# A change to a kernel

A Trainium2 kernel in Tile. Each change is traced through the code before it is run; then its result is given, and at the end why.

## The inputs

From the reference program:

~~~python
D_MODEL = 1024
BATCH = 1
SEQ = 512
DEPTH = 1
MEM_LEN = 256
GDN_DK = 128
GDN_DV = 128
GDN_HEADS = D_MODEL // GDN_DV
GDN_CONV = 4
GDN_CHUNK = 64
NSA_DH = 128
NSA_HEADS = D_MODEL // NSA_DH
NSA_KV_HEADS = 2
CMP_BLOCK = 32
CMP_STRIDE = 16
CMP_HIDDEN = 256
SEL_BLOCK = 64
SEL_TOPK = 8
WINDOW = 256
NSA_QBLOCK = 64
ROPE_THETA = 10000.0
XA_HEADS = 4
XA_DH = D_MODEL // XA_HEADS
N_GROUPS = 4
EXPERTS_PER_GROUP = 8
N_EXPERTS = N_GROUPS * EXPERTS_PER_GROUP
TOPK_IN_GROUP = 2
D_FF_EXPERT = D_MODEL // 4
DN_ALPHA = (2.0 * DEPTH) ** 0.25
DN_BETA = (8.0 * DEPTH) ** -0.25
LN_EPS = 1e-5
RMS_EPS = 1e-6
IN_WIDTH = sum(IN_SPLITS)
kernel_name = "hybrid_gdn_nsa_memxattn_hmoe_deepnorm"
~~~

The reference program's inputs, by name, type and shape:

~~~text
x: float32 [1, 512, 1024]
mem: float32 [1, 256, 1024]
positions: int32 [1, 512]
w_in: float32 [1, 1024, 8744]
gdn_conv_w: float32 [1, 4, 3072]
gdn_a_log: float32 [1, 8]
gdn_dt_bias: float32 [1, 8]
gdn_norm_w: float32 [1, 128]
cmp_pe: float32 [1, 2, 32, 128]
cmp_w1: float32 [1, 2, 4096, 256]
cmp_b1: float32 [1, 2, 256]
cmp_w2: float32 [1, 2, 256, 128]
w_out: float32 [1, 1024, 1024]
ln1_g: float32 [1, 1024]
ln1_b: float32 [1, 1024]
xa_wq: float32 [1, 1024, 1024]
xa_wkv: float32 [1, 1024, 2048]
xa_wo: float32 [1, 1024, 1024]
ln2_g: float32 [1, 1024]
ln2_b: float32 [1, 1024]
moe_w_group: float32 [1, 1024, 4]
moe_b_group: float32 [1, 4]
moe_w_expert: float32 [1, 1024, 32]
moe_b_expert: float32 [1, 32]
moe_w_gate: float32 [1, 32, 1024, 256]
moe_w_up: float32 [1, 32, 1024, 256]
moe_w_down: float32 [1, 32, 256, 1024]
ln3_g: float32 [1, 1024]
ln3_b: float32 [1, 1024]
~~~

## The kernel

This version passes the check below. Parts that the changes do not touch are left out, as marked.

~~~python
import math
from contextlib import ExitStack
import numpy as np
import concourse.bass as bass
import concourse.bacc as bacc
import concourse.tile as tile
from concourse import mybir
from concourse.bass_utils import run_bass_kernel_spmd
import concourse._compat as _compat
def _warn_once_fixed(msg, *args, **kwargs):
    pass
_compat.warn_once_per_call_stack = _warn_once_fixed
_compat.log.warn_once_per_call_stack = _warn_once_fixed
FT = mybir.dt.float32
FR = mybir.dt.float32r
BF = mybir.dt.bfloat16
I32 = mybir.dt.int32
U32 = mybir.dt.uint32
AF = mybir.ActivationFunctionType
OP = mybir.AluOpType
AX = mybir.AxisListType
PSUM = bass.MemoryType.PSUM
S, D, M = 512, 1024, 256
NT = S // 128
KD = D // 128
H = 8
CONV_CH = 3072
G_Q, G_K, G_V, G_Z, G_B = 0, 1024, 2048, 3072, 4096
N_Q, C_K, C_V, S_K, S_V, W_K, W_V, N_G, M_G = 4112, 5136, 5392, 5648, 5904, 6160, 6416, 6672, 6696
NBLK = 31
WB = 260
ALPHA = 2.0 ** 0.25
LN_EPS = 1e-5
RMS_EPS = 1e-6
NEG = -1e30
SC = 128.0 ** -0.5
XSC = 256.0 ** -0.5
NE = 32
CAP = 64
# ... lines 40 to 69 left out
def body(tc, I, O, dbg=None):
    nc = tc.nc
    ctx = ExitStack()
    with ctx:
        _body(ctx, tc, nc, I, O, dbg or {})
def _body(ctx, tc, nc, I, O, dbg):
    V, A, T, G = nc.vector, nc.scalar, nc.tensor, nc.gpsimd
    cst = ctx.enter_context(tc.tile_pool(name="cst", bufs=1))
    sml = ctx.enter_context(tc.tile_pool(name="sml", bufs=2))
    wk = ctx.enter_context(tc.tile_pool(name="wk", bufs=2))
    big = ctx.enter_context(tc.tile_pool(name="big", bufs=1))
    ps = ctx.enter_context(tc.tile_pool(name="ps", bufs=2, space=PSUM))
    early = ExitStack()
    ep = early.enter_context(tc.tile_pool(name="ep", bufs=1))
    dr = ctx.enter_context(tc.tile_pool(name="dr", bufs=2, space=bass.MemoryType.DRAM))
    def sub(i):
        return {k: v[0] for k, v in I.items() if k in i}
    def dump(name, ap):
        if name in dbg:
            nc.sync.dma_start(dbg[name], ap)
    cs = cst.tile([128, C_END - 512], FT, name="cs")
    nc.scalar.dma_start(cs, I["cst"][:, 512:])
    rowb = ep.tile([128, 2, H], FT, name="rowb")
# ... lines 93 to 95 left out
    U = cs[:, C_U - 512:C_U - 384]
# ... lines 97 to 99 left out
    def B8(shape, dt=FT):
        return big.tile(shape, dt, name="b8", bufs=NB8)
    def t512(shape, dt=FT):
        return wk.tile(shape, dt, name="t512", bufs=6)
    def pair():
        return [B8([128, 2, D]) for _ in range(2)]
    def rows_of(pr):
        return lambda t: pr[t // 2][:, t % 2]
    def load_rows(dst, src):
        nc.sync.dma_start(dst, src.rearrange("(t p) d -> p t d", p=128))
    def split(hi, lo, src, eng=V):
        A.activation(hi, src, AF.Copy)
        eng.tensor_tensor(lo, src, hi.bitcast(FT), op=OP.subtract)
    def load_w(src, c0, n, eng=V, loads=1, splits=1):
        raw = B8([128, KD, WB])
        for k in pieces(loads):
            nc.sync.dma_start(raw[:, k, :n], src[128 * k.start:128 * k.stop, c0:c0 + n].rearrange("(k p) c -> p k c", p=128))
        hi = B8([128, KD, WB], FR)
        lo = B8([128, KD, WB], FR)
        for k in pieces(splits):
            split(hi[:, k, :n], lo[:, k, :n], raw[:, k, :n], eng)
        return hi, lo
    def pieces(m):
        return [slice(KD // m * i, KD // m * (i + 1)) for i in range(m)]
# ... lines 124 to 128 left out
    bfm = ep.tile([128, 5, 128], BF, name="bfm")
# ... lines 130 to 134 left out
    ones = cst.tile([128, 128], FT, name="ones")
# ... lines 136 to 139 left out
    def dense(blocks, cur=None):
        load = lambda b: load_w(*b[1:4], eng=G if b[0] in POOL_PARTS else V, splits=SPL.get(b[0], 1))
        cur = cur or load(blocks[0])
        for j, b in enumerate(blocks):
            nxt = load(blocks[j + 1]) if j + 1 < len(blocks) else None
            yield from b[4](*cur)
            yield b[0]
            cur = nxt
    class Weave:
        def __init__(self, gen):
            self.gen, self.done = gen, set()
        def fill(self, us, limit=None):
            while us > 0 and self.gen is not None and limit not in self.done:
                try:
                    x = next(self.gen)
                except StopIteration:
                    self.gen = None
                    return
                if isinstance(x, str):
                    self.done.add(x)
                else:
                    us -= x
        def until(self, label):
            self.fill(1e9, label)
        def chain(self, gen, limit=None):
            for us in gen:
                self.fill(us, limit)
    def mm3(out, wh, wl, xh, xl, first=True, last=True):
        T.matmul(out, wh, xh, start=first, stop=False)
        T.matmul(out, wh, xl, start=False, stop=False)
        T.matmul(out, wl, xh, start=False, stop=last)
    def transposes(dst_psum, srcs):
        for i, s_ in enumerate(srcs):
            T.transpose(dst_psum[:, i * 128:(i + 1) * 128], s_, ident)
    def rsqrt(out, x, tmp):
        V.tensor_scalar(out.bitcast(I32), x.bitcast(I32), -0.5, float(0x5F3759DF), op0=OP.mult, op1=OP.add)
        for _ in range(3):
            V.tensor_tensor(tmp, out, out, op=OP.mult)
            V.scalar_tensor_tensor(tmp, tmp, -0.5, x, op0=OP.mult, op1=OP.mult)
            V.scalar_tensor_tensor(out, tmp, 1.5, out, op0=OP.add, op1=OP.mult)
    def rsqrt1(out, x, xh, tmp):
        V.tensor_scalar(out.bitcast(I32), x.bitcast(I32), -0.5, float(0x5F3759DF), op0=OP.mult, op1=OP.add)
        for _ in range(3):
            V.tensor_scalar(tmp, out, out, xh, op0=OP.mult, op1=OP.mult)
            V.tensor_scalar(out, tmp, 1.5, out, op0=OP.add, op1=OP.mult)
    def to_T(dh, dl, src, n_tok_tiles):
        for k in range(KD):
            p = ps.tile([128, 512], FT, name="tp")
            for t in range(n_tok_tiles):
                T.transpose(p[:, t * 128:(t + 1) * 128], src(t, k), ident)
            n = n_tok_tiles * 128
            split(dh[k // 4][:, k % 4, :n], dl[k // 4][:, k % 4, :n], p[:, :n])
    def parts_T(src):
        sh, sl = ([B8([128, 4, S], FR) for _ in range(2)] for _ in range(2))
        def part(t):
            for q in range(2):
                p = ps.tile([128, 512], FT, name="tp")
                transposes(p, [src(t)[:, (4 * q + i) * 128:(4 * q + i + 1) * 128] for i in range(4)])
                pv = p.rearrange("p (a b) -> p a b", a=4)
                split(sh[q][:, :, t * 128:(t + 1) * 128], sl[q][:, :, t * 128:(t + 1) * 128], pv)
        return sh, sl, part
# ... lines 201 to 203 left out
    ropec = ep.tile([128, S], FT, name="ropec")
    ropes = ep.tile([128, S], FT, name="ropes")
    def before(engine):
        return [i for i in nc.cur_bb.bb.instructions if i.engine == engine][-1]
    def rotary():
# ... lines 209 to 213 left out
        G.tensor_scalar(ang, ang, freq, None, op0=OP.mult)
        MAGIC = 12582912.0
        G.tensor_scalar(rr, ang, 1.0 / (2 * math.pi), MAGIC, op0=OP.mult, op1=OP.add)
        G.tensor_scalar(rr, rr, MAGIC, None, op0=OP.subtract)
# ... lines 218 to 222 left out
    def rotary_sines():
        with tc.issue_after(before(mybir.EngineType.Activation)):
            A.activation(ropec, ropes, AF.Sin, scale=0.5)
            A.activation(ropes, ropes, AF.Sin)
        G.tensor_scalar(ropes, ropes, sgn, None, op0=OP.mult)
        G.tensor_tensor(ropec, ropec, ropec, op=OP.mult)
        G.tensor_scalar(ropec, ropec, -2.0, 1.0, op0=OP.mult, op1=OP.add)
        dump("ropec", ropec)
        dump("ropes", ropes)
    cwn = ep.tile([96, 128], FT, name="cwn")
    nc.gpsimd.dma_start(cwn, I["gdn_conv_w"][0].rearrange("k (c p) -> (k c) p", p=128))
    p = ps.tile([128, 512], FT, name="tp")
    T.transpose(p[:, :96], cwn, ident[:96, :96])
    cw = ep.tile([128, 96], FT, name="cw")
    A.activation(cw, p[:, :96], AF.Copy)
    w_in = I["w_in"][0]
    def proj_tok(hi, lo, n, t, out):
        for k in range(KD):
            yield n * 3 / 2400
            mm3(out, xh[k // 4][:, k % 4, t * 128:(t + 1) * 128], xl[k // 4][:, k % 4, t * 128:(t + 1) * 128],
                hi[:, k, :n], lo[:, k, :n], first=k == 0, last=k == KD - 1)
    def proj_ch(hi, lo, c, out):
        for k in range(KD):
            yield 0.65
            mm3(out, hi[:, k, c * 128:(c + 1) * 128], lo[:, k, c * 128:(c + 1) * 128],
                xh[k // 4][:, k % 4], xl[k // 4][:, k % 4], first=k == 0, last=k == KD - 1)
    nwb = ep.tile([128, 128], FT, name="nwb")
# ... lines 250 to 252 left out
    zl = ep.tile([128, NT, D - 3 * WB], FT, name="zl")
    ab = ep.tile([128, NT, 16], FT, name="ab")
    def z_block(j):
        def emit(hi, lo):
            n = WB if j < 3 else WB - 16
            for t in range(NT):
                p = ps.tile([128, 512], FT, name="mm")
# ... lines 260 to 271 left out
    def z_last():
        for t in range(NT):
            m_ = rows_of(merged)(t)[:, WB * 3:D]
            V.tensor_tensor(m_, m_, zl[:, t], op=OP.mult)
    NH = NT * H
    fl = lambda t: t.rearrange("p a b -> p (a b)")
    ea = ep.tile([128, H], FT, name="ea")
    beta, gx, gp, gs, gu, gg, gcum, gcn, egc, egn, egl, ekd = (
        ep.tile([128, NT, H], FT, name=n)
        for n in ("beta", "gx", "gp", "gs", "gu", "gg", "gcum", "gcn", "egc", "egn", "egl", "ekd"))
    def token_gates():
        A.activation(ea, rowb[:, 0], AF.Exp)
        A.activation(beta, ab[:, :, 0:H], AF.Tanh, scale=0.5)
        V.tensor_scalar(beta, beta, 0.5, 0.5, op0=OP.mult, op1=OP.add)
        V.tensor_tensor(gx, ab[:, :, H:], rowb[:, 1:2, :].to_broadcast([128, NT, H]), op=OP.add)
        V.tensor_scalar(gu, gx, -1.0, None, op0=OP.mult)
        V.tensor_tensor(gu, gu, gx, op=OP.min)
        A.activation(gu, gu, AF.Exp)
        V.tensor_scalar(gs, gu, 2.0, None, op0=OP.add)
        V.reciprocal(gs, gs)
        V.tensor_tensor(gs, gs, gu, op=OP.mult)
        V.tensor_tensor(gu, gs, gs, op=OP.mult)
# ... lines 294 to 297 left out
        V.tensor_tensor(gp, gp, gs, op=OP.mult)
        V.scalar_tensor_tensor(gp, gx, 0.0, gp, op0=OP.max, op1=OP.add)
        V.scalar_tensor_tensor(gg, gp, -1.0, ea[:, None, :].to_broadcast([128, NT, H]), op0=OP.mult, op1=OP.mult)
        p = ps.tile([128, 512], FT, name="tp")
# ... lines 302 to 310 left out
    ng = ep.tile([128, NT, 24], FT, name="ng")
    def m_block(j):
        c0 = N_G + WB * j
        n = min(WB, 8744 - c0)
        def emit(hi, lo):
            for t in range(NT):
                p = ps.tile([128, 512], FT, name="mm")
# ... lines 318 to 335 left out
    def conv_silu(ct, pp, out):
        acc = t512([128, S])
        A.activation(acc, pp, AF.Copy, scale=cw[:, 72 + ct:73 + ct])
        for s_ in (1, 2, 3):
            c_ = 24 * (3 - s_) + ct
            V.scalar_tensor_tensor(acc[:, s_:], pp[:, :S - s_], cw[:, c_:c_ + 1], acc[:, s_:],
                                   op0=OP.mult, op1=OP.add)
        th = t512([128, S])
        A.activation(th, acc, AF.Tanh, scale=0.5)
        V.scalar_tensor_tensor(out, th, 1.0, acc, op0=OP.add, op1=OP.mult)
    sst = ep.tile([128, 2, NT, H], FT, name="sst")
    GD = [{}, {}]
    def gdn_proj(hf, which, j):
        base, ct0 = {"q": (G_Q, 0), "k": (G_K, 8), "v": (G_V, 16)}[which]
        g = GD[hf]
        def emit(hi, lo):
# ... lines 352 to 355 left out
            for c in range(2):
                i = 2 * j + c
                h = 4 * hf + i
                p = ps.tile([128, 512], FT, name="mm")
                yield from proj_ch(hi, lo, c, p)
                ct = ct0 + h
                if which == "v":
                    vt = t512([128, NT, 128])
                else:
                    vt = g[which][:, i]
                conv_silu(ct, p, fl(vt))
                pt = ps.tile([128, 512], FT, name="tp")
                transposes(pt, [vt[:, t] for t in range(NT)])
                if which == "k":
                    A.activation(fl(g["kn"][:, i]), pt, AF.Copy)
                    for t in range(NT):
                        A.activation(sq(), pt[:, t * 128:(t + 1) * 128], AF.Square, accum_out=sst[:, 0, t, h:h + 1])
                else:
                    for t in range(NT):
                        if which == "q":
                            A.activation(sq(), pt[:, t * 128:(t + 1) * 128], AF.Square, accum_out=sst[:, 1, t, h:h + 1])
                        else:
                            A.activation(g["v"][:, i, t], pt[:, t * 128:(t + 1) * 128], AF.Copy,
                                         scale=g["rinv"][:, t, i:i + 1])
        return ("%s%d%d" % (which, hf, j), w_in, base + 512 * hf + 256 * j, 256, emit)
    def sq():
        return wk.tile([128, 128], FT, name="sq")
    def gdn_inverse(hf):
        g = GD[hf]
        kT, kN = g["k"], g["kn"]
        sm = lambda n: sml.tile([128, NT, 4], FT, name=n)
# ... lines 387 to 393 left out
        V.scalar_tensor_tensor(rinv, rinv, 0.5, se, op0=OP.mult, op1=OP.mult)
# ... lines 395 to 398 left out
        for i in range(4):
            pd = ps.tile([128, 512], FT, name="ga", bufs=4)
# ... lines 401 to 407 left out
            pk = ps.tile([128, 512], FT, name="ga", bufs=4)
# ... lines 409 to 421 left out
        XB, XT = B8([128, 4, 16, 32]), B8([128, 4, NT, 128])
# ... lines 423 to 451 left out
        pp = ps.tile([128, 16, 32], FT, name="ga", bufs=4)
# ... lines 453 to 457 left out
        p1 = ps.tile([128, 16, 32], FT, name="ga", bufs=4)
# ... lines 459 to 461 left out
        p2 = ps.tile([128, 16, 32], FT, name="ga", bufs=4)
# ... lines 463 to 465 left out
        V.tensor_tensor(XC, XC, p1, op=OP.add)
        V.tensor_tensor(XTC, XTC, p2, op=OP.add)
# ... lines 468 to 470 left out
        pp = ps.tile([128, 16, 32], FT, name="ga", bufs=4)
# ... lines 472 to 481 left out
        p1 = ps.tile([128, 16, 32], FT, name="ga", bufs=4)
# ... lines 483 to 485 left out
        p2 = ps.tile([128, 16, 32], FT, name="ga", bufs=4)
# ... lines 487 to 492 left out
        for u0 in (0, 8):
            pp = ps.tile([128, 8, 64], FT, name="ga", bufs=4)
# ... lines 495 to 497 left out
            A.activation(pd[64:128], pp[64:128], AF.Copy)
            pbs.append(pd)
            yield 1.0
        for u0 in (0, 8):
            pd = pbs[u0 // 8]
            p2 = ps.tile([128, 8, 64], FT, name="ga", bufs=4)
# ... lines 504 to 511 left out
    def gdn_scan(hf):
        g = GD[hf]
        kT, kN, qT, vN, qk, XT, wpos = (g[n] for n in ("k", "kn", "q", "v", "qk", "xt", "wpos"))
        if not merged:
            merged.extend(pair())
        def qks(t):
            pq = ps.tile([128, 512], FT, name="ga", bufs=4)
            for i in range(4):
                T.matmul(pq[:, i * 128:(i + 1) * 128], kT[:, i, t], qT[:, i, t], start=True, stop=True)
            for i in range(4):
                V.scalar_tensor_tensor(qk[:, i, t], pq[:, i * 128:(i + 1) * 128], wpos[:, t, i:i + 1],
                                       qk[:, i, t], op0=OP.mult, op1=OP.mult)
        St = None
        qks(0)
        for t in range(NT):
            hc = lambda i: slice(4 * hf + i, 4 * hf + i + 1)
            if t:
                pks = ps.tile([128, 512], FT, name="ga", bufs=4)
                for i in range(4):
                    T.matmul(pks[:, i * 128:(i + 1) * 128], kT[:, i, t], St[:, i], start=True, stop=True)
                R = t512([128, 4, 128])
# ... lines 533 to 536 left out
                pq = ps.tile([128, 512], FT, name="ga", bufs=4)
# ... lines 538 to 542 left out
                yield 1.0
            else:
                rr_ = lambda i: vN[:, i, 0]
                o = t512([128, 4, 128])
            pv = ps.tile([128, 512], FT, name="ga", bufs=4)
# ... lines 548 to 554 left out
            if t < NT - 1:
                pS = ps.tile([128, 512], FT, name="ga", bufs=4)
# ... lines 557 to 559 left out
                if t:
                    for i in range(4):
                        V.scalar_tensor_tensor(Sn[:, i], St[:, i], egl[:, t, hc(i)], pS[:, i * 128:(i + 1) * 128],
                                               op0=OP.mult, op1=OP.add)
                else:
                    V.tensor_copy(fl(Sn), pS)
            po = ps.tile([128, 512], FT, name="ga", bufs=4)
            for i in range(4):
                T.matmul(po[:, i * 128:(i + 1) * 128], qk[:, i, t], vn[:, i], start=True, stop=True)
            if t:
                V.tensor_tensor(fl(o), fl(o), po, op=OP.add)
            else:
                V.tensor_copy(fl(o), po)
            so = sml.tile([128, 4], FT, name="so")
            for i in range(4):
                A.activation(sq(), o[:, i], AF.Square, accum_out=so[:, i:i + 1])
            q1, q2, rs_ = (sml.tile([128, 4], FT, name=n) for n in ("q1", "q2", "rs_"))
# ... lines 577 to 580 left out
            for i in range(4):
                h = 4 * hf + i
                V.scalar_tensor_tensor(rows_of(merged)(t)[:, h * 128:(h + 1) * 128], o[:, i], rs_[:, i:i + 1], nwb,
                                       op0=OP.mult, op1=OP.mult)
            if t < NT - 1:
                St = Sn
            yield 1.0
    def rope(out, pp):
        xs = t512([128, S])
        A.activation(xs[0:64], pp[64:128], AF.Copy)
        A.activation(xs[64:128], pp[0:64], AF.Copy)
        V.tensor_tensor(out, pp, ropec, op=OP.mult)
        V.tensor_tensor(xs, xs, ropes, op=OP.mult)
        V.tensor_tensor(out, out, xs, op=OP.add)
    NS = {}
    def nsa_proj(base, j=0):
        def tile_of(n, shape):
            if n not in NS:
                NS[n] = B8(shape)
            return NS[n]
        def emit(hi, lo):
            if base in (S_V, W_V):
                svw = tile_of("svw", [128, NT, 512])
                o = 0 if base == S_V else 256
                for t in range(NT):
                    p = ps.tile([128, 512], FT, name="mm")
# ... lines 607 to 612 left out
            for c in range(2):
                p = ps.tile([128, 512], FT, name="mm")
                yield from proj_ch(hi, lo, c, p)
                if base == C_V:
                    A.activation(dst[:, o + c], p, AF.Copy)
                else:
                    rope(dst[:, o + c], p)
        return ("n%d" % (base + 256 * j), w_in, base + 256 * j, 256, emit)
    def compress():
        ckv = NS['ckv']
        pen = ep.tile([64, 128], FT, name="pen")
        nc.scalar.dma_start(pen, I["cmp_pe"][0].rearrange("j l d -> (j l) d"))
        p = ps.tile([128, 512], FT, name="tp")
        T.transpose(p[:, :64], pen, ident[:64, :64])
        peT = ep.tile([128, 2, 32], FT, name="peT")
# ... lines 628 to 636 left out
        for j in range(2):
            V.memset(blk[j][:, :, 62:64], 0.0)
            for g in range(2):
                for hh in range(2):
                    V.tensor_tensor(blk[j][:, 16 * hh:16 * hh + 16, 31 * g:31 * g + 31],
                                    ckv[:, 2 * j + g, 16 * hh:16 * hh + 496].rearrange("p (n l) -> p l n", l=16),
                                    peT[:, j, 16 * hh:16 * hh + 16, None].to_broadcast([128, 16, 31]), op=OP.add)
        ph = ps.tile([128, 512], FT, name="ga", bufs=4)
        for c in range(8):
# ... lines 646 to 649 left out
            for l in range(4):
                for j in range(2):
                    T.matmul(ph[64 * j:64 * j + 64, :256], blk[j][:, 4 * c + l], w1[:, j, l],
                             start=(c == 0 and l == 0), stop=(c == 7 and l == 3))
            yield 1.0
        hx = t512([128, 256])
        V.tensor_tensor(hx, ph[:, :256], b1, op=OP.add)
        ht = t512([128, 256])
        V.tensor_tensor(ht, hx, hx, op=OP.mult)
        V.tensor_scalar(ht, ht, 0.044715, 1.0, op0=OP.mult, op1=OP.add)
        V.tensor_tensor(ht, ht, hx, op=OP.mult)
        A.activation(ht, ht, AF.Tanh, scale=math.sqrt(2.0 / math.pi))
        V.scalar_tensor_tensor(hx, ht, 1.0, hx, op0=OP.add, op1=OP.mult)
        p = ps.tile([128, 512], FT, name="tp")
# ... lines 664 to 666 left out
        kc = ep.tile([128, 64], FT, name="kc")
        vc = ep.tile([32, 2, 128], FT, name="vc")
        p = ps.tile([128, 512], FT, name="tp")
# ... lines 670 to 672 left out
        for g in range(2):
            p = ps.tile([128, 512], FT, name="tp")
# ... lines 675 to 678 left out
    def nsa_scores(t, h):
# ... lines 680 to 684 left out
        p1 = ps.tile([128, 512], FT, name="ga", bufs=4)
        T.matmul(p1[:, :nk * 128], q, skw[:, g, :nk * 128], start=True, stop=False)
        T.matmul(p1[:, t * 128:nk * 128], identb, mcb, start=False, stop=True)
        p2 = ps.tile([128, 512], FT, name="ga", bufs=4)
# ... lines 689 to 694 left out
        mx = sml.tile([128, 3], FT, name="mx")
# ... lines 696 to 699 left out
        PP = B8([128, 2, 1024])
        P = PP[:, 0]
        rs = sml.tile([128, 3], FT, name="rs")
# ... lines 703 to 708 left out
        a = sml.tile([128, 3], FT, name="a3")
# ... lines 710 to 712 left out
        V.tensor_scalar(a, a, 0.25, None, op0=OP.mult)
        return PP, a
    def nsa_values(t, h, PP, a):
# ... lines 716 to 720 left out
        PT = PTf.rearrange("p (a b) -> p a b", a=8)
        pa = ps.tile([128, 512], FT, name="tp")
        transposes(pa, [P[:, j * 128:(j + 1) * 128] for j in range(nk)])
        pb = ps.tile([128, 512], FT, name="tp")
# ... lines 725 to 730 left out
        po = ps.tile([128, 512], FT, name="mm")
# ... lines 732 to 741 left out
        c = slice(h * 128, (h + 1) * 128)
        m_ = rows_of(merged)(t)[:, c]
        V.scalar_tensor_tensor(o_, rows_of(thB)(t)[:, c], 1.0, o_, op0=OP.add, op1=OP.mult)
        G.tensor_tensor(m_, m_, o_, op=OP.add)
    thB = []
    def nsa():
        wait, n = [], 0
        for h in range(H):
            W.until(HEAD[h])
            if h == 6:
                MT.update((n_, [B8([128, 4, S], FR) for _ in range(2)]) for n_ in "hl")
                MT["w"] = load_w(I["w_out"][0], 0, 256, eng=G if "w" in POOL_PARTS else V)
            for t in range(NT):
                wait.append((t, h) + nsa_scores(t, h))
                yield Y0
                if len(wait) > DEPTH:
# ... lines 758 to 767 left out
    MT = {}
    def merged_T(k):
        p = ps.tile([128, 512], FT, name="tp")
        transposes(p, [rows_of(merged)(t)[:, k * 128:(k + 1) * 128] for t in range(NT)])
        split(MT["h"][k // 4][:, k % 4], MT["l"][k // 4][:, k % 4], p)
    def bcast_rows(gname, bname, eng=nc.scalar):
        t_ = B8([128, 2, D])
        for i, n in enumerate((gname, bname)):
            src = I[n]
            eng.dma_start(t_[:, i], bass.AP(tensor=src.tensor, offset=src.offset, ap=[[0, 128], [1, D]]))
        return t_[:, 0], t_[:, 1]
    def ln_stats(src, eps=LN_EPS):
        st = sml.tile([128, 2, 6], FT, name="bst")
        for n in range(2):
            V.bn_stats(st[:, n], src[n])
        mv = sml.tile([128, 2], FT, name="bmv")
        V.bn_aggr(mv, st)
        ve = sml.tile([128, 2], FT, name="bve")
        V.tensor_scalar(ve[:, 0:1], mv[:, 1:2], eps, None, op0=OP.add)
        V.tensor_scalar(ve[:, 1:2], mv[:, 1:2], eps, -0.5, op0=OP.add, op1=OP.mult)
        rs = sml.tile([128, 1], FT, name="brs")
        tt = sml.tile([128, 1], FT, name="btt")
        rsqrt1(rs, ve[:, 0:1], ve[:, 1:2], tt)
        nm = sml.tile([128, 1], FT, name="bnm")
        V.scalar_tensor_tensor(nm, mv[:, 0:1], -1.0, rs, op0=OP.mult, op1=OP.mult)
        return rs, nm
    def ln_apply(src, r, gt, bt, st, fast=False, store=None):
        rs, nm = st
        for n in range(2):
            c = slice(512 * n, 512 * n + 512)
            A.activation(r[:, c], src[n], AF.Identity, bias=nm, scale=rs)
            V.tensor_tensor(r[:, c], r[:, c], gt[:, c], op=OP.mult)
            (V if fast else G).tensor_tensor(r[:, c], r[:, c], bt[:, c], op=OP.add)
            if store is not None:
                nc.sync.dma_start(store[:, c], r[:, c])
    def dense_ln(sh, sl, W, resid, gname, bname, out, after, w0, fill=None, raw=None):
        gt, bt = (None, None) if raw else bcast_rows(gname, bname)
        def block(w, j, t):
            hi, lo = w
            p = ps.tile([128, 512], FT, name="mm")
            for k in range(KD):
                mm3(p[:, :256], sh(k, t), sl(k, t), hi[:, k, :256], lo[:, k, :256], first=k == 0, last=k == KD - 1)
            c = slice(256 * j, 256 * j + 256)
            V.scalar_tensor_tensor(out(t)[:, c], resid(t)[:, c], ALPHA, p[:, :256], op0=OP.mult, op1=OP.add)
        ws = [w0]
        for j in range(2):
            ws.append(load_w(W, 256 * (j + 1), 256))
            for t in range(NT):
                block(ws[j], j, t)
        ws = [ws[2], load_w(W, 768, 256)]
        halves = lambda t: [out(t)[:, 512 * n:512 * n + 512] for n in range(2)]
        if raw:
            st, ready = {}, None
            for i, (j, t) in enumerate(ORDER):
                block(ws[j - 2], j, t)
                if i == 0:
                    load_next(L1)
                if ready is not None:
                    raw(ready)
                    after(ready, st[ready])
# ... lines 828 to 834 left out
        for t in range(NT):
# ... lines 836 to 838 left out
            block(ws[1], 3, t)
            ln_apply(halves(t), out(t), gt, bt, ln_stats(halves(t)), fast=t == NT - 1)
        for t in (NT - 2, NT - 1):
            if fill:
                fill(t)
            after(t)
    ybuf = dr.tile([2 * S, D], FT, name="ybuf", bufs=1)
    def clear_ybuf(eng):
        z = t512([128, 512])
        G.memset(z, 0.0)
        eng.dma_start(ybuf.rearrange("(p a) (b c) -> p (a b) c", p=128, b=2), z[:, None, :].to_broadcast([128, 16, 512]))
    ME = {}
    def mem_load():
        clear_ybuf(nc.sync)
        memh, meml = B8([128, KD, M], FR), B8([128, KD, M], FR)
        mn = B8([128, 2, D])
        load_rows(mn, I["mem"][0])
        to_T([memh[:, 0:4], memh[:, 4:8]], [meml[:, 0:4], meml[:, 4:8]],
             lambda t, k: mn[:, t, k * 128:(k + 1) * 128], 2)
        ME.update(h=memh, l=meml, k=B8([128, KD, M]), v=B8([128, 2, D]))
    def mem_block(j):
        def emit(hi, lo):
            if not ME:
                mem_load()
            memh, meml = ME["h"], ME["l"]
            if j < 4:
                for c in range(2):
                    p = ps.tile([128, 512], FT, name="mm")
                    for k in range(KD):
                        yield 0.33
                        mm3(p[:, :M], hi[:, k, c * 128:(c + 1) * 128], lo[:, k, c * 128:(c + 1) * 128],
                            memh[:, k], meml[:, k], first=k == 0, last=k == KD - 1)
                    A.activation(ME["k"][:, 2 * j + c], p[:, :M], AF.Copy)
            else:
                for t in range(2):
                    p = ps.tile([128, 512], FT, name="mm")
                    for k in range(KD):
                        yield 0.33
                        mm3(p[:, :256], memh[:, k, t * 128:(t + 1) * 128], meml[:, k, t * 128:(t + 1) * 128],
                            hi[:, k, :256], lo[:, k, :256], first=k == 0, last=k == KD - 1)
                    A.activation(ME["v"][:, t, 256 * (j - 4):256 * (j - 4) + 256], p[:, :256], AF.Copy)
        return ("x%d" % j, I["xa_wkv"][0], 256 * j, 256, emit)
    h1p = []
    def q_block(j):
        def emit(hi, lo):
            if j == 0:
                ME["q"] = [B8([128, 4, S]) for _ in range(2)]
            for c in range(2):
                p = ps.tile([128, 512], FT, name="mm")
                for k in range(KD):
                    yield 0.65
                    mm3(p, hi[:, k, c * 128:(c + 1) * 128], lo[:, k, c * 128:(c + 1) * 128],
                        h1p[0][k // 4][:, k % 4], h1p[1][k // 4][:, k % 4], first=k == 0, last=k == KD - 1)
                A.activation(ME["q"][j // 2][:, 2 * (j % 2) + c], p, AF.Copy)
        return ("g%d" % j, I["xa_wq"][0], 256 * j, 256, emit)
    P3 = lambda w, hf: [gdn_proj(hf, w, j) for j in range(2)]
    NP = lambda *bs: [nsa_proj(b) for b in bs]
# ... lines 896 to 899 left out
    W = Weave(dense(blocks, first))
# ... lines 901 to 920 left out
    def after(t):
        if not h1p:
            h1p.extend(parts_T(rows_of(h1)))
        h1p[2](t)
    by_tok = lambda p: lambda k, t: p[k // 4][:, k % 4, t * 128:(t + 1) * 128]
    dense_ln(by_tok(MT["h"]), by_tok(MT["l"]), I["w_out"][0], rows_of(h1), "ln1_g", "ln1_b", rows_of(h1), after,
             w0=MT["w"], fill=lambda t: W.fill(6, "x%d" % (XB - 1)))
    dump("h1", h1[0])
    W.until("g3")
    qx = ME["q"]
    PP = []
    for t in range(NT):
        PP.append(B8([128, 2, 1024]))
        P = PP[t][:, 0].rearrange("p (a b) -> p a b", a=4)
        sc = [ps.tile([128, 2, M], FT, name="ga", bufs=4) for _ in range(2)]
        mx = sml.tile([128, 4], FT, name="xmx")
# ... lines 937 to 943 left out
        rs = sml.tile([128, 4], FT, name="xrs")
# ... lines 945 to 952 left out
    for t in range(NT):
        P = PP[t][:, 0].rearrange("p (a b) -> p a b", a=4)
        PT = PP[t][:, 1].rearrange("p (a b) -> p a b", a=8)
        for q in range(2):
            p = ps.tile([128, 512], FT, name="tp")
# ... lines 958 to 961 left out
    for t in range(NT):
        PT = PP[t][:, 1].rearrange("p (a b) -> p a b", a=8)
        for q in range(2):
            po = ps.tile([128, 4, 128], FT, name="ga", bufs=4)
# ... lines 966 to 971 left out
    def load_gu(e, q):
        w = B8([128, 2, 4, 256])
        for i, n in enumerate(("moe_w_gate", "moe_w_up")):
            nc.sync.dma_start(w[:, i], I[n][0, e].rearrange("(p k) c -> p k c", k=KD)[:, 4 * q:4 * q + 4])
        return w
    def load_down(e):
        w = B8([128, 2, D])
        nc.sync.dma_start(w, I["moe_w_down"][0, e].rearrange("(p k) c -> p k c", k=2))
        return w
    WT, use = {}, []
    for pr in range(NE // 2 + 1):
# ... lines 983 to 986 left out
    def load_next(n):
        for e, q in use[:n]:
            WT[e, q] = load_gu(e, q) if q < 2 else load_down(e)
        del use[:n]
    early.close()
    late = ctx.enter_context(tc.tile_pool(name="late", bufs=1))
    identr = late.tile([128, 128], FR, name="identr")
    V.tensor_copy(identr, ident)
    mb = late.tile([128, 2, 128], BF, name="r_mb")
    V.tensor_copy(mb[:, 0], cs[:, C_US - 512:C_US - 384])
    V.memset(mb[:, 1], 1.0)
    wr = late.tile([128, KD, 40], FT, name="wr")
# ... lines 999 to 1002 left out
    rb = late.tile([128, 40], FT, name="rb")
# ... lines 1004 to 1006 left out
    gb = late.tile([128, 2, KD], FT, name="gb")
    gbp = late.tile([128, 2, KD], FT, name="gbp")
# ... lines 1009 to 1013 left out
    ws2 = late.tile([128, 2, 40], FT, name="ws2")
    for i, w_ in enumerate((wr, wb)):
        V.tensor_reduce(ws2[:, i], w_.rearrange("p k c -> p c k"), axis=AX.X, op=OP.add)
    def router_sums():
        p = ps.tile([128, 512], FT, name="tp")
        pv = p[:, :80].rearrange("p (a b) -> p a b", a=2)
        T.matmul(pv, ones, ws2, start=True, stop=True)
        A.activation(ws2, pv, AF.Copy)
        V.tensor_tensor(ws2[:, 1], ws2[:, 1], rb, op=OP.add)
    lg = late.tile([128, NT, 40], FT, name="lg")
    h2, h2r = h1, rows_of(h1)
    hh, hl, hw = [], [], []
    PL = {}
    def raw(t):
        if t == 0:
            router_sums()
        PL[t] = pl = ps.tile([128, 512], FT, name="ga", bufs=4)
        for q in range(2):
            p = ps.tile([128, 512], FT, name="tp")
            transposes(p, [h2r(t)[:, (4 * q + i) * 128:(4 * q + i + 1) * 128] for i in range(4)])
            hT = t512([128, 4, 128])
            A.activation(fl(hT), p, AF.Copy)
            for i in range(4):
                T.matmul(pl[:, :40], hT[:, i], wr[:, 4 * q + i], start=q + i == 0, stop=q + i == 4)
    def after(t, st):
        if t % 2 == 0:
            hh.append(late.tile([128, 2, D], FR, name="hh0") if t == 0 else B8([128, 2, D], FR))
            hl.append(B8([128, 2, D], FR))
        rs, nm = st
        ks = pieces(2 if t == NT - 1 else 1)
        by_k = h2r(t).rearrange("a (p k) -> a k p", k=KD)
        ph, pl = (rows_of(x)(t).rearrange("a (k p) -> a k p", k=KD) for x in (hh, hl))
        for k in ks:
            A.activation(ph[:, k], by_k[:, k], AF.Identity, bias=nm, scale=rs)
# ... lines 1048 to 1055 left out
    c8 = lambda n, shape=None, dt=FT: late.tile(shape or [128, NT, 8], dt, name=n)
    iota = cs[:, C_E8 - 512:C_E8 - 480]
    slots = cs[:, C_SLOT - 512:C_SLOT - 448]
# ... lines 1059 to 1062 left out
    MS = c8("r_m", [128, NT, 2, NE])
# ... lines 1064 to 1069 left out
    def route(t):
        V.max(out=gm[:, t], in_=lg[:, t, 0:8])
        V.max_index(out=gi[:, t], in_max=gm[:, t], in_values=lg[:, t, 0:8])
# ... lines 1073 to 1076 left out
        V.max(out=em[:, t], in_=el[:, t])
        V.max_index(out=ei[:, t], in_max=em[:, t], in_values=el[:, t])
# ... lines 1079 to 1081 left out
        pr = ps.tile([128, 512], FT, name="tp")
# ... lines 1083 to 1085 left out
        md = late.tile([128, 2, NE], FT, name="r_md", bufs=2)
# ... lines 1087 to 1089 left out
    load_next(L0)
    dense_ln(o_tok(oh), o_tok(ol), I["xa_wo"][0], rows_of(h1), "ln2_g", "ln2_b", rows_of(h2), after, w0, raw=raw)
    dump("h2", h2[0])
    def weights():
# ... lines 1094 to 1097 left out
        V.tensor_reduce(gsum, ge, axis=AX.X, op=OP.add)
# ... lines 1099 to 1110 left out
        pr = ps.tile([128, 512], FT, name="tp")
# ... lines 1112 to 1114 left out
        V.tensor_reduce(cmax, cnt, axis=AX.X, op=OP.max)
# ... lines 1116 to 1119 left out
    def swiglu(ph):
        th = t512([128, 256])
        A.activation(th, ph[:, :256], AF.Tanh, scale=0.5)
        V.scalar_tensor_tensor(th, th, 1.0, ph[:, :256], op0=OP.add, op1=OP.mult)
        hx = t512([128, 2, 128])
        V.tensor_tensor(hx.rearrange("p k a -> p a k"), th.rearrange("p (a k) -> p a k", k=2),
                        ph[:, 256:].rearrange("p (a k) -> p a k", k=2), op=OP.mult)
        p = ps.tile([128, 512], FT, name="tp")
        transposes(p, [hx[:, 0], hx[:, 1]])
        hT = t512([128, 2, 128])
        A.activation(fl(hT), p[:, :256], AF.Copy)
        return hT
    def scatter(yt, idx):
        G.indirect_dma_start(out=ybuf[:, :], out_offset=bass.IndirectOffsetOnAxis(ap=idx, axis=0),
                             in_=yt, in_offset=None, bounds_check=2 * S - 1, oob_is_err=False)
    quads = {}
    def gather(q):
        sel2 = [t512([128, 2, 4, 64], FR) for _ in range(2)]
        sel = lambda t: sel2[t // 2][:, t % 2]
        for t in range(NT):
            V.tensor_tensor(sel(t), slots[:, None, :].to_broadcast([128, 4, 64]),
                            rank[:, t, 4 * q:4 * q + 4, None].to_broadcast([128, 4, 64]), op=OP.is_equal)
        xg = B8([128, KD, 256])
        def part(p, d, ts):
            for t in ts:
                sv = sel(t).rearrange("p a b -> p (a b)")
                c = slice(128 * d, 128 * d + 128)
                T.matmul(p, rows_of(hh)(t)[:, c], sv, start=t == 0, stop=False)
                T.matmul(p, rows_of(hl)(t)[:, c], sv, start=False, stop=t == NT - 1)
        def affine(d, p):
            if d // 2 % 2:
                A.activation(xg[:, d], p, AF.Identity, bias=gbp[:, 1, d:d + 1], scale=gbp[:, 0, d:d + 1])
            else:
                V.tensor_scalar(xg[:, d], p, gbp[:, 0, d:d + 1], gbp[:, 1, d:d + 1], op0=OP.mult, op1=OP.add)
        d0 = 0
        if q == 0:
            d0 = 4
            P = [ps.tile([128, 512], FT, name="ga", bufs=4) for _ in range(d0)]
            for d in range(d0):
                part(P[d][:, :256], d, range(NT - 1))
            for d in range(d0):
                part(P[d][:, :256], d, range(NT - 1, NT))
                affine(d, P[d][:, :256])
        quads[q] = [xg, sel]
        def rest():
            for d in range(d0, KD, 2):
                p = ps.tile([128, 2, 256], FT, name="mm")
                for i in range(2):
                    part(p[:, i], d + i, range(NT))
                for i in range(2):
                    affine(d + i, p[:, i])
        if q:
            rest()
        return rest
    def places(q):
        sel = quads[q][1]
        for pp in range(2):
            e = 4 * q + 2 * pp
            pi = ps.tile([128, 512], FT, name="tp")
# ... lines 1179 to 1181 left out
            ix = late.tile([128, 1], I32, name="idx", bufs=6)
            wx = late.tile([128, 1], FT, name="wx", bufs=6)
            for i in range(2):
                h = slice(64 * i, 64 * i + 64)
                V.tensor_scalar(ix[h], pi[h, 3 * i:3 * i + 1], 2048.0, None, op0=OP.add)
                V.tensor_reduce(wx[h], pi[h, 3 * i + 1:3 * i + 3], axis=AX.X, op=OP.add)
            quads[q].append((ix, wx))
        if q < NQ - 1:
            quads[q].append(B8([128, 2, D]))
            return
        selT.append(B8([128, 2, 512], FR))
        for pp in range(2):
            p = ps.tile([128, 512], FT, name="tp")
            for t in range(NT):
                T.matmul(p[:, 128 * t:128 * t + 128], sel(t)[:, 2 * pp:2 * pp + 2].rearrange("p a b -> p (a b)"), identr,
                         start=True, stop=True)
            A.activation(selT[0][:, pp], p, AF.Copy)
        yparts.extend(B8([128, 2, D], FR) for _ in range(2))
    NQ = NE // 4
    selT, yparts, gb8 = [], [], []
    def rows_whole(ts, gt, bt):
        hw.append(B8([128, 2, D]))
        E = G if ts[0] else V
        for t in ts:
            h = rows_of(hw)(t)
            hk = [rows_of(x)(t).bitcast(FT).rearrange("a (k p) -> a p k", k=KD) for x in (hl, hh)]
            E.tensor_tensor(h.rearrange("a (p k) -> a p k", k=KD), hk[0], hk[1], op=OP.add)
            E.tensor_tensor(h, h, gt, op=OP.mult)
            E.tensor_tensor(h, h, bt, op=OP.add)
    def load_gb():
        w = t512([8, 512])
        for i, n in enumerate(("ln2_g", "ln2_b", "ln3_g", "ln3_b")):
            nc.scalar.dma_start(w[2 * i:2 * i + 2], I[n][0].rearrange("(a c) -> a c", a=2))
        return w
    def split_gb(w):
        wh, wl = (t512([8, 512], FR) for _ in range(2))
        A.activation(wh, w, AF.Copy)
        V.tensor_tensor(wl, w, wh.bitcast(FT), op=OP.subtract)
        gb8.extend((wh, wl))
    def spread(i):
        t_ = B8([128, 2, D])
        for j in range(4):
            p = ps.tile([128, 512], FT, name="tp")
            for u in range(2):
                T.matmul(p, identr[0:8, 4 * i + j:4 * i + j + 1].to_broadcast([8, 128]), gb8[u], start=u == 0, stop=u == 1)
            A.activation(t_[:, j // 2, 512 * (j % 2):512 * (j % 2) + 512], p, AF.Copy)
        return t_[:, 0], t_[:, 1]
    def load_y(t, yk):
        for k in range(2):
            nc.sync.dma_start(yk[:, k], ybuf[S * k + 128 * t:S * k + 128 * t + 128])
    def gate_up(pr, prev=None, last=False):
        q, pp = pr // 2, pr % 2
        if not pp:
            rest = gather(q)
        xg = quads[q][0]
        if pr == 2:
            gb8.append(load_gb())
        load_next(6)
        ph = ps.tile([128, 512], FT, name="ga", bufs=4)
        hT = None
        for k in range(KD):
            if pr == 0 and k == 4:
                rest()
            if prev is not None and k == (KB_LAST if last else KBACK):
                hT = swiglu(prev)
            if last and k == KD_LAST:
                down(pr - 1, hT)
            for i in range(2):
                T.matmul(ph[64 * i:64 * i + 64], xg[:, k, 128 * pp + 64 * i:128 * pp + 64 * i + 64],
                         WT[2 * pr + i, k // 4][:, :, k % 4], start=k == 0, stop=k == KD - 1)
        if not pp:
            if q == 0:
                weights()
            places(q)
        return ph, hT
    def down(pr, hT):
        q, pp = pr // 2, pr % 2
        idx, wx = quads[q][2 + pp]
        for n in range(2):
            py = ps.tile([128, 512], FT, name="ga", bufs=4)
            for k in range(2):
                for i in range(2):
                    T.matmul(py[64 * i:64 * i + 64], hT[:, k, 64 * i:64 * i + 64],
                             WT[2 * pr + i, 2][:, k, 512 * n:512 * n + 512], start=k == 0, stop=k == 1)
            c = slice(512 * n, 512 * n + 512)
            if q == NQ - 1:
                yh, yl = (y[:, pp, c] for y in yparts)
                A.activation(yh, py, AF.Identity, scale=wx[:, 0:1])
                V.scalar_tensor_tensor(yl, py, wx[:, 0:1], yh.bitcast(FT), op0=OP.mult, op1=OP.subtract)
            else:
                A.activation(quads[q][4][:, pp, c], py, AF.Identity, scale=wx[:, 0:1])
        if q < NQ - 1:
            scatter(quads[q][4][:, pp], idx[:, :1])
    cur = gate_up(0)
    for pr in range(NE // 2 - 1):
        last = pr == NE // 2 - 2
        nxt = gate_up(pr + 1, cur[0], last)
        if not last:
            down(pr, nxt[1])
        if pr == NE // 4:
            mid = {i.engine: i for i in nc.cur_bb.bb.instructions}
        if pr == PSP:
            split_gb(gb8.pop())
            gb2 = spread(0)
        if pr == NE // 2 - 3:
            rows_whole((0, 1), *gb2)
            rows_whole((2, 3), *gb2)
            gt, bt = spread(1)
        if pr == NE // 2 - 2:
            yk = [B8([128, 2, D]) for _ in range(NT)]
            for t in range(NT):
                load_y(t, yk[t])
        cur = nxt
    cols = [slice(512 * n, 512 * n + 512) for n in range(2)]
    eps3 = LN_EPS / ALPHA ** 2
    c15 = late.tile([128, 1], FT, name="c15")
    V.memset(c15, 1.5)
    def tail(yk):
        pr = [[ps.tile([128, 512], FT, name=n, bufs=b) for _ in range(2)]
              for n, b in (("mm", 2), ("ga", 4), ("ga", 4), ("tp", 2))]
        row = lambda t, n: yk[t][:, 0, cols[n]]
        mv, rs = [[late.tile([128, w], FT, name="%s%d" % (n, t)) for t in range(NT)] for n, w in (("fmv", 2), ("frs", 1))]
        def gathered(t):
            G.tensor_tensor(yk[t][:, 0], yk[t][:, 0], rows_of(hw)(t), op=OP.add)
            def ones_of(pp, n):
                for i, y in enumerate(yparts):
                    T.matmul(pr[t][n], selT[0][:, pp, 128 * t:128 * t + 128], y[:, pp, cols[n]], start=pp + i == 0,
                             stop=(t in BY_V or t == 0) and pp + i == 2)
            def second(n):
                if t not in BY_V:
                    T.matmul(pr[t][n], ident, yk[t][:, 1, cols[n]], start=False, stop=t > 0)
            for n in range(2):
# ... lines 1314 to 1321 left out
        def summed(t):
            st = sml.tile([128, 2, 6], FT, name="bst")
# ... lines 1324 to 1331 left out
            ve = sml.tile([128, 2], FT, name="bve")
            q = sml.tile([128, 1], FT, name="btt")
# ... lines 1334 to 1336 left out
            if t < NT - 1:
                nm = sml.tile([128, 1], FT, name="bnm")
# ... lines 1339 to 1351 left out
        def centred(t, n):
            V.scalar_tensor_tensor(row(t, n), row(t, n), mv[t][:, 0:1], gt[:, cols[n]], op0=OP.subtract, op1=OP.mult)
        def scaled(t):
            for n in range(2):
                r = row(t, n)
                if t == NT - 1:
                    V.scalar_tensor_tensor(r, r, rs[t], bt[:, cols[n]], op0=OP.mult, op1=OP.add)
                elif (t, n) in BY_G:
                    A.activation(r, r, AF.Identity, scale=rs[t][:, 0:1], bias=M[t])
                    G.tensor_tensor(r, r, gt[:, cols[n]], op=OP.mult)
                    G.tensor_tensor(r, r, bt[:, cols[n]], op=OP.add)
                else:
                    A.activation(r, r, AF.Identity, scale=rs[t][:, 0:1])
                    G.tensor_tensor(r, r, bt[:, cols[n]], op=OP.add)
                nc.sync.dma_start(O["out"][128 * t:128 * t + 128, cols[n]], r)
        BY_V, BY_G = (), ((0, 0), (0, 1))
        M = [None] * NT
        for t in range(NT):
            gathered(t)
        for t in range(NT):
            summed(t)
            for n in range(2):
                if t < NT - 1 and (t, n) not in BY_G:
                    centred(t, n)
            scaled(t)
# ... lines 1377 to 1384 left out
    with tc.If(most > CAP):
# ... lines 1386 to 1390 left out
        for t in range(NT):
            for q in range(2):
                p = ps.tile([128, 512], FT, name="tp")
                transposes(p, [rows_of(hw)(t)[:, 4 * q + i:D:KD] for i in range(4)])
                A.activation(hT2[q][:, :, t * 128:(t + 1) * 128], p.rearrange("p (a b) -> p a b", a=4), AF.Copy)
        for e in range(NE):
            ce = nc.values_load(cmi[0:1, 1 + e:2 + e], min_val=0, max_val=2 * S)
            with tc.If(ce > CAP):
                gu, dn = [load_gu(e, q) for q in range(2)], load_down(e)
                for t in range(NT):
                    ph = ps.tile([128, 512], FT, name="ga", bufs=4)
# ... lines 1402 to 1406 left out
                    for n in range(2):
                        py = ps.tile([128, 512], FT, name="ga", bufs=4)
# ... lines 1409 to 1412 left out
        yk = [B8([128, 2, D]) for _ in range(NT)]
        for t in range(NT):
            load_y(t, yk[t])
        tail(yk)
SPL = {"k00": 2}
ZA, ZB, ZC, ZD, ZE = 2.0, 2.5, 1.5, 1.4, 2.0
NB8, KBACK, PSP = 21, 6, 12
KB_LAST, KD_LAST = 3, 7
L0, L1 = 6, 8
ORDER = ((2, 0), (3, 0), (2, 1), (3, 1), (2, 2), (3, 2), (2, 3), (3, 3))
DEPTH, Y0, Y1, Y2 = 1, 1.5, 1.1, 1.1
XB, XN = 6, "x3"
GATES = ("m0", "z0", "m4", "m1", "m5", "z1", "m2", "z2", "m6", "m3", "m7")
HEAD = ("m4", "m5", "z1", "m2", "m6", "m3", "m7", "m7")
POOL_PARTS = ("q00", "q01", "v00", "v01", "k10", "k11", "q10", "q11", "v10", "v11")
_INS = ["x", "mem", "positions", "w_in", "gdn_conv_w", "gdn_a_log", "gdn_dt_bias", "gdn_norm_w", "cmp_pe", "cmp_w1",
        "cmp_b1", "cmp_w2", "w_out", "ln1_g", "ln1_b", "xa_wq", "xa_wkv", "xa_wo", "ln2_g", "ln2_b", "moe_w_group",
        "moe_b_group", "moe_w_expert", "moe_b_expert", "moe_w_gate", "moe_w_up", "moe_w_down", "ln3_g", "ln3_b"]
def kernel(**inputs):
    nc = bacc.Bacc("TRN2", target_bir_lowering=False, num_devices=1)
    arrays = {f"in_{n}_dram": np.ascontiguousarray(inputs[n]) for n in _INS}
    arrays["in_cst_dram"] = constants()
    I = {n[3:-5]: nc.dram_tensor(n, a.shape, mybir.dt.from_np(a.dtype), kind="ExternalInput").ap()
         for n, a in arrays.items()}
    O = {"out": nc.dram_tensor("out_0_dram", (S, D), FT, kind="ExternalOutput").ap()}
    with tile.TileContext(nc) as tc:
        body(tc, I, O)
    r = run_bass_kernel_spmd(nc, [arrays], core_ids=[0])
    return r.results[0]["out_0_dram"].reshape(1, S, D)
~~~

## The check

Each version is built for the chip and then run in the instruction-level simulator with its race detector on. The run must end, and the outputs must be finite and agree with the reference within bounds. A version can fail by a data race, a semaphore race, a deadlock, NaN or inf, wrong values, a read of memory that it has not written, or a refusal by the build. The simulator fills memory that was never written with NaN and refuses most reads of bytes that still belong to an earlier tile. Tile gives a tile its slot at its first write; tiles of one tag take their slots in the order in which the code first writes them, while other ready work may be reordered; a deadlock over slots is found when the kernel is built. The race detector takes semaphore waits and drains, with what follows from them, as order. Queue order serves between TensorE's matmuls and transposes, except in the row-tile case below; on another engine it does not order a compute instruction's write after an earlier compute instruction's read, whatever the distance. It also counts as data races, when nothing orders them, two engines on one PSUM bank and 32-partition quadrant, reads included; two matmuls from different row tiles of one tiling mode into one bank and quadrant; and two Pool instructions in which different Q7 cores both read or both write the same 16 partitions, the cores being counted from each operand's start partition. A wait on an engine's compute instruction covers its earlier compute instructions. Most reads of SBUF or PSUM bytes last written under another tensor's name are refused, padding included.

## Change 1, to the kernel above

~~~diff
--- before.py
+++ after.py
@@ -1198,16 +1198,15 @@
             A.activation(selT[0][:, pp], p, AF.Copy)
         yparts.extend(B8([128, 2, D], FR) for _ in range(2))
     NQ = NE // 4
-    selT, yparts, gb8 = [], [], []
-    def rows_whole(ts, gt, bt):
-        hw.append(B8([128, 2, D]))
-        E = G if ts[0] else V
-        for t in ts:
-            h = rows_of(hw)(t)
-            hk = [rows_of(x)(t).bitcast(FT).rearrange("a (k p) -> a p k", k=KD) for x in (hl, hh)]
-            E.tensor_tensor(h.rearrange("a (p k) -> a p k", k=KD), hk[0], hk[1], op=OP.add)
-            E.tensor_tensor(h, h, gt, op=OP.mult)
-            E.tensor_tensor(h, h, bt, op=OP.add)
+    selT, yparts, gb8, gb2 = [], [], [], []
+    def row_whole(t):
+        if t % 2 == 0:
+            hw.append(B8([128, 2, D]))
+        h = rows_of(hw)(t)
+        hk = [rows_of(x)(t).bitcast(FT).rearrange("a (k p) -> a p k", k=KD) for x in (hl, hh)]
+        V.tensor_tensor(h.rearrange("a (p k) -> a p k", k=KD), hk[0], hk[1], op=OP.add)
+        V.tensor_tensor(h, h, gb2[0][0], op=OP.mult)
+        V.tensor_tensor(h, h, gb2[0][1], op=OP.add)
     def load_gb():
         w = t512([8, 512])
         for i, n in enumerate(("ln2_g", "ln2_b", "ln3_g", "ln3_b")):
@@ -1231,7 +1230,7 @@
             nc.sync.dma_start(yk[:, k], ybuf[S * k + 128 * t:S * k + 128 * t + 128])
     def gate_up(pr, prev=None, last=False):
         q, pp = pr // 2, pr % 2
-        if not pp:
+        if pr == 0:
             rest = gather(q)
         xg = quads[q][0]
         if pr == 2:
@@ -1244,6 +1243,8 @@
                 rest()
             if prev is not None and k == (KB_LAST if last else KBACK):
                 hT = swiglu(prev)
+                if pr in ROWS_AT:
+                    row_whole(ROWS_AT.index(pr))
             if last and k == KD_LAST:
                 down(pr - 1, hT)
             for i in range(2):
@@ -1276,16 +1277,16 @@
     for pr in range(NE // 2 - 1):
         last = pr == NE // 2 - 2
         nxt = gate_up(pr + 1, cur[0], last)
+        if pr % 2 == 0 and not last:
+            gather(pr // 2 + 1)
         if not last:
             down(pr, nxt[1])
         if pr == NE // 4:
             mid = {i.engine: i for i in nc.cur_bb.bb.instructions}
         if pr == PSP:
             split_gb(gb8.pop())
-            gb2 = spread(0)
+            gb2.append(spread(0))
         if pr == NE // 2 - 3:
-            rows_whole((0, 1), *gb2)
-            rows_whole((2, 3), *gb2)
             gt, bt = spread(1)
         if pr == NE // 2 - 2:
             yk = [B8([128, 2, D]) for _ in range(NT)]
@@ -1416,7 +1417,8 @@
         tail(yk)
 SPL = {"k00": 2}
 ZA, ZB, ZC, ZD, ZE = 2.0, 2.5, 1.5, 1.4, 2.0
-NB8, KBACK, PSP = 21, 6, 12
+NB8, KBACK, PSP = 21, 6, 9
+ROWS_AT = (11, 12, 13, 14)
 KB_LAST, KD_LAST = 3, 7
 L0, L1 = 6, 8
 ORDER = ((2, 0), (3, 0), (2, 1), (3, 1), (2, 2), (3, 2), (2, 3), (3, 3))
~~~

### Trace

1. The diff, hunk by hunk.
 - `rows_whole` becomes `row_whole(t)`, always on V. It calls `hw.append(B8([128, 2, D]))` for even t and reads `gb2[0]`. `gb2` becomes a list.
 - `if not pp:` becomes `if pr == 0:`, so `gate_up` gathers only q = 0.
 - `row_whole(ROWS_AT.index(pr))` is added after `swiglu(prev)` inside `gate_up`.
 - The main loop calls `gather(pr // 2 + 1)` after `gate_up` for even pr, before `down(pr, ...)`. `spread(0)` is appended to `gb2`. The two `rows_whole` calls go.
 - `PSP` moves from 12 to 9, and `ROWS_AT = (11, 12, 13, 14)`.
 - Tags touched: `b8` (21 slots), `t512` (6), and PSUM `mm`, `tp` and `ga`.

2. Does each gather come before its use? Trip pr=0 runs `gate_up(1)`, then `gather(1)`. Trip 1 runs `gate_up(2)`, whose `xg = quads[q][0]` finds q=1. Trip 12 runs `gather(7)`, and `gate_up(14)` in trip 13 uses it. Trip 14 has `last` true and skips the gather. In `gate_up`, `rest` is only called under `pr == 0 and k == 4`, where it is bound. Indices close.

3. Is `gb2[0]` filled before `row_whole(0)`? Trip pr=9 ends with `gb2.append(spread(0))`. `gate_up(11)` runs in trip 10, with k==6 reaching `row_whole(0)`. Trips 11, 12 and 13 do rows 1 to 3. `gate_up(14)` has `last` false, so k==6 holds there too. hw[0] is appended at t=0 and hw[1] at t=2. The operands are SBUF fp32 on VectorE, all starting at partition 0, which is legal.

4. Does `t512` overflow? From trip 9 to the `spread(1)` of trip 13, `wh` and `wl` stay live. Add the two `sel2` tiles from `gather(6)` (trip 10) until `places(6)` in `gate_up(12)`. In that span `swiglu` takes th and hx, making 6. hT is first written after hx has consumed th, so it takes th's slot. At `gather(6)` itself the set is wh, wl, hT and two sel, which is 5. Six slots suffice.

5. Now the `b8` tag, where slots are given in code order of first writes. `load_next` has written 6 (L0) + 8 (L1) tiles before the experts, then 6 per `gate_up`. After `gate_up(n)` that is 20 + 6n, of 32·3 = 96. Each pair uses 4 gate/up tiles in `gate_up` and 2 in `down`. The lines that order `use` are left out, but the counts do not depend on that order. Standing tiles: two `hl` plus `hh[1]` (hh[0] sits in `late`), so 3.

6. First trip: at `xg(1)`, after `gate_up(1)`, 26 are loaded. `gate_up(0)` and `gate_up(1)` consume 8, leaving 18; with the 3 standing tiles that is 21. Is `xg(1)` then a 22nd? The y tile of `down(0)` is first written after `xg(1)`, so it seemed that the down weights could not be released.

7. That is too strict. `down` first does `T.matmul(py[...], hT..., WT[2 * pr + i, 2]...)` into `ga`. Only the following activation writes y. hT(0) exists after `swiglu` in `gate_up(1)`, and `ga` holds ph(1), py, py, within 4. These matmuls are ready work that does not need `xg(1)`, so the two down weights are released. Held: 16 + 3 = 19; `xg(1)` is 20 and y(0) is 21. It fits, and the same refinement explains why the original fits its y tile.

8. A middle trip: the loads of `gate_up(2)`. 32 are loaded; gate/up 0 to 2 consume 12 and down 0 and 1 consume 4, leaving 16. Add 3 and `xg(1)`: 20. y(0) is released after its scatters. It still fits.

9. Now trips 9 and 10, where two long-lived tiles come in. In trip 9 `spread(0)` takes a `b8` slot, read until `row_whole(3)` in `gate_up(14)`. In trip 10 `gate_up(11)` first writes its six loads, then `row_whole(0)` first writes hw[0]. That tile lives to the tail (`gathered` reads `rows_of(hw)(t)`). Only afterwards does `gather(6)` first write `xg(6)`.

10. Does `xg(6)` get a slot? Give every release possible without it:
 - Loaded after `gate_up(11)`: 20 + 66 = 86, so the list of 96 has not run out.
 - Consumed gate/up tiles, pairs 0 to 11: 48.
 - Consumed down tiles, pairs 0 to 10, counting the py matmuls of `down(10)` as in step 7: 22.
 - Weights still held: 16. These cannot be used yet, since `gate_up(12)` reads `quads[6][0]`, which is `xg(6)`.
 - Could `down(11)` go early? Its py tiles come after ph(12) in tag `ga`, and ph(12) is first written by a matmul on `xg(6)`. No.
 - `hl` twice and `hh[1]`: `gather(7)` and the later `row_whole` calls still read them. 3.
 - `gb2`'s tile: 1. hw[0]: 1.
 - xg(5) and y(4) are counted as already released.
 Total held: 16 + 3 + 1 + 1 = 21 = NB8. `xg(6)` is the 22nd.

11. Can something later free one? hl/hh[1] are also read by `gather(6)` and `gather(7)`. The `gb2` tile waits for `row_whole(1)` to `row_whole(3)`. `row_whole(2)` writes hw[1], another `b8` tile later in order than `xg(6)`; `row_whole(3)` writes into that tile. The held weights wait for `xg(6)`, or for later pairs. So no released slot can reach `xg(6)`: the affine writes wait for a slot whose holders wait for those writes.

12. Does the original avoid this? There `gb2` is written in trip 12, after the loads are used up at 96. With 56 gate/up and 26 down tiles consumed, 14 are left. 14 + 3 leaves room for y(6), `spread(0)` and `xg(7)`; the hw tiles come in trip 13 after `gate_up(14)` has used more weights. The count agrees with 21 slots there.

13. Remaining places: `gather` for q>0 uses `mm` in the same two-bank rotation; `places(q)` still reads sel(q) before it is let go. Nothing there fails earlier than the build's scheduling.

14. Weighing: the slot shortage at `xg(6)` holds on every schedule, because it counts only tiles that cannot be released. The unseen lines order `use` but do not lower the printed load counts, unless the list is shorter than 96. The forecast is a deadlock over `b8` slots, found when the kernel is built.

Verdict before the run: it deadlocks (chance of passing: 7 in 100).

### Result

The version deadlocked.

~~~text
DeadlockException: Deadlock detected!
Tile mm_10810 (needed by I-10811, InstMatmult from kernel.py::1147) is waiting for a slot of tag 'mm' (without tag= or offset=, a tile's tag is its name) of pool 'ps' (bufs=2); all of that tag's slots are held by mm_10772, mm_10791.
Tile b8_10771 (needed by I-10808, InstActivation from kernel.py::1151) is waiting for a slot of tag 'b8' (without tag= or offset=, a tile's tag is its name) of pool 'big' (bufs=21); all of that tag's slots are held by b8_10479, b8_10482, b8_10485, b8_10488, b8_10616, b8_10618, b8_10620, b8_10623, b8_10626, b8_10629, b8_10701, b8_10718, b8_10720, b8_10722, b8_10725, b8_10728, b8_10731, b8_10757, b8_9069, b8_9297, b8_9298.
If the tiles on a line above must be live at the same time, raise bufs= for their tag or give some of them another tag.
  line 1440, in kernel: with tile.TileContext(nc) as tc:
~~~

## Trying a fix

Step 10 found it: `b8_10771`, wanted at line 1151, is `xg(6)`, and its 21 named holders match that count; the `mm` line follows. Pair 11 in `ROWS_AT` puts `hw[0]` ahead of `xg(6)`. The repair must let `xg(6)` come first, with `PSP` kept at 9.

~~~diff
--- before.py
+++ after.py
@@ -1419,5 +1419,5 @@
 ZA, ZB, ZC, ZD, ZE = 2.0, 2.5, 1.5, 1.4, 2.0
 NB8, KBACK, PSP = 21, 6, 9
-ROWS_AT = (11, 12, 13, 14)
+ROWS_AT = (12, 13, 14, 15)
 KB_LAST, KD_LAST = 3, 7
 L0, L1 = 6, 8
~~~

Without `hw[0]`, `xg(6)` is the 21st tile; y(5) then takes a slot freed by pair 12's weights, whose `ph` is the fourth `ga` tile. At `xg(7)`: 14 weights, 3 standing, `gb2` and `hw[0]` make 19, so `xg(7)` and y(6) reach exactly 21. Row 3 runs in `gate_up(15)`, before `tail`. The risk is the absent spare slot in trips 10 and 12, or a fault hidden until now; the counts favour a pass. Chance of passing: 83 in 100.

The patched version passed the check.

The run confirms that moving each row one pair later lets the build find slots and that the values agree; it does not test the two full counts of 21 one by one, and the patched version was not run on a chip. The patch cures the fault: the early `gather`, the rows on V and `PSP = 9` stay. It gives up one pair of lead for each row, and row 3 now falls in `gate_up(15)`. The printed code shows no second place to mend.

## Why change 1 failed

The rule is the check's: tiles of one tag are first written in the order in which the code writes them, so a tile can wait only for holders whose last use does not itself need that tile. With `bufs=21`, the first write of a long-lived tile just before a gather has to leave the gather's own tile a slot that is free, or that comes free without that tile.

Before the change, two things protected these lines: `gb2` was written only in trip 12, after the last loads, and the `hw` tiles only in trip 13, after the last gather. The counts come from the code, except that they, and the count at `xg(7)` in the try, take `use` to hold 96 tiles, three for each expert, and the lines that fill it are left out.

On a chip. The build stops while the instructions are being ordered, so no program exists and nothing reaches a chip.

The trace in hindsight. Steps 9 to 11 decided it, and they hold. The first doubt of step 6 was corrected in step 7 before anything rested on it.

For the count at `xg(6)`, the result settles the doubt of step 14 about the length of `use`, whose filling is left out: the spacing of the listed ids fits 12 gate/up and 4 down tiles still held. It also bears out that `xg(5)` and `y(4)` were free. The patched version adds that the early `spread(0)` can stay: taking `hw[0]` out of the span before `gather(6)` was enough.

To carry over. When a change moves the first write of long-lived tiles, or a gather, within a shared tag, count at each new first write the tiles whose readers come later, against `bufs`. Allow only the releases that do not themselves wait for that write.
